# A change to a kernel

A Trainium2 kernel in Tile. Each change is traced through the code before it is run; then its result is given, and at the end why.

## The inputs

From the reference program:

~~~python
D_MODEL = 2048
BATCH = 1
SEQ = 256
DEPTH = 2
EPS = 1e-6
F32 = jnp.float32
N_GROUPS = 4
GROUP_WIDTH = D_MODEL // N_GROUPS
CHUNK = 64
GLA_HEADS = 4
GLA_DV = GROUP_WIDTH // GLA_HEADS
GLA_DK = GLA_DV // 2
GLA_GATE_RANK = 16
GLA_GATE_NORMALIZER = 16.0
RET_HEADS = 4
RET_DK = GROUP_WIDTH // RET_HEADS
RET_DV = GROUP_WIDTH // RET_HEADS
RET_ROT_BASE = 10000.0
SWA_Q_HEADS = 8
SWA_KV_HEADS = 2
SWA_HD = GROUP_WIDTH // SWA_Q_HEADS
WINDOW = 128
ROPE_THETA = 500000.0
ROPE_DIM = SWA_HD // 4
HG_HEADS = 4
HG_EXPAND = GROUP_WIDTH // HG_HEADS
HG_DV = GROUP_WIDTH // HG_HEADS
D_FF = ((8 * D_MODEL + 3 * 256 - 1) // (3 * 256)) * 256
IN_WIDTH = sum(IN_SPLITS)
kernel_name = "hymba_style_gla_ret_swa_hgrn2_adaln"
_drawn_inputs = setup_inputs
def setup_inputs(seed: int = 0) -> dict:
    key = jax.random.key(seed)
    ks = jax.random.split(key, 20)
    def nrm(k, shape, scale):
        return jax.random.normal(k, shape, F32) * scale
    return {
        "x": nrm(ks[0], (BATCH, SEQ, D_MODEL), 1.0),
        "c": nrm(ks[1], (BATCH, D_MODEL), 1.0),
        "positions": jnp.broadcast_to(jnp.arange(SEQ, dtype=jnp.int32), (BATCH, SEQ)),
        "w_ada": nrm(ks[2], (DEPTH, D_MODEL, 6 * D_MODEL), 0.5 * D_MODEL ** -0.5),
        "b_ada": nrm(ks[3], (DEPTH, 6 * D_MODEL), 0.02),
        "norm1_w": 1.0 + nrm(ks[4], (DEPTH, D_MODEL), 0.02),
        "w_in": nrm(ks[5], (DEPTH, D_MODEL, IN_WIDTH), D_MODEL ** -0.5),
        "gla_gate_w2": nrm(ks[6], (DEPTH, GLA_GATE_RANK, GLA_HEADS * GLA_DK), GLA_GATE_RANK ** -0.5),
        "gla_gate_b2": nrm(ks[7], (DEPTH, GLA_HEADS * GLA_DK), 0.1),
        "gla_norm_w": 1.0 + nrm(ks[8], (DEPTH, GLA_DV), 0.02),
        "swa_sinks": nrm(ks[9], (DEPTH, SWA_Q_HEADS), 0.5),
        "hgrn_lb": nrm(ks[10], (DEPTH, HG_HEADS * HG_EXPAND), 1.0),
        "hgrn_norm_w": 1.0 + nrm(ks[11], (DEPTH, HG_DV), 0.02),
        "w_out": nrm(ks[12], (DEPTH, D_MODEL, D_MODEL), D_MODEL ** -0.5),
        "norm2_w": 1.0 + nrm(ks[13], (DEPTH, D_MODEL), 0.02),
        "w_ffn_in": nrm(ks[14], (DEPTH, D_MODEL, 2 * D_FF), D_MODEL ** -0.5),
        "w_ffn_down": nrm(ks[15], (DEPTH, D_FF, D_MODEL), D_FF ** -0.5),
        "final_norm_w": 1.0 + nrm(ks[16], (D_MODEL,), 0.02),
    }
def setup_inputs(seed=0):
    import zlib
    import numpy as np
    out = dict(_drawn_inputs(seed))
    spreads = {}
    factors = {'norm1_w': 5.935,
     'gla_gate_b2': 8.0,
     'gla_norm_w': 8.0,
     'swa_sinks': 64.0,
     'hgrn_lb': 7.325,
     'hgrn_norm_w': 8.0,
     'norm2_w': 6.787,
     'final_norm_w': 8.41}
    for name, (base, spread) in spreads.items():
        noise = np.random.default_rng([zlib.crc32(name.encode()), seed]).standard_normal(out[name].shape)
        drawn = base * np.exp(spread * noise) if base else spread * noise
        out[name] = __import__('jax').numpy.asarray(drawn.astype(out[name].dtype))
    for name, factor in factors.items():
        out[name] = (out[name] * factor).astype(out[name].dtype)
    return out
~~~

## The kernel

This version passes the check below. Parts that the changes do not touch are left out, as marked.

~~~python
import math
from collections import deque
from contextlib import ExitStack
import numpy as np
import concourse.bass as bass
import concourse.tile as tile
from concourse import mybir
from concourse._compat import with_exitstack
F32 = mybir.dt.float32
F32R = mybir.dt.float32r
I32 = mybir.dt.int32
U8 = mybir.dt.uint8
AF = mybir.ActivationFunctionType
ALU = mybir.AluOpType
AX = mybir.AxisListType
P = 128
S = 256
NT = 2
D = 2048
KT = D // P
L = 2
DFF = 5632
EPS = 1e-6
HGC = 128.0 ** -0.5
TWO_PI = 2.0 * math.pi
MAGIC = 12582912.0
C1 = 6.28125
C2 = 2029.0 / 1048576.0
C3 = TWO_PI - C1 - C2
LA = 3
NRAW = 9
NBIG = 24
CF = {}
_o = 0
for _n, _w in (("swam", 256), ("ifr", 64), ("ifs", 8), ("D", 1024), ("lvm", 448), ("ident", 128)):
    CF[_n] = (_o, _o + _w)
    _o += _w
CF_W = _o
CF_K = CF["D"][0]
ROWS = {"n1": 0, "n2": 32, "lb": 64, "b2": 72}
NROWS = 76
def const_tables():
# ... lines 43 to 61 left out
    for lv in range(7):
        B = 1 << lv
# ... lines 64 to 68 left out
def decoder(ctx: ExitStack, tc: tile.TileContext, x_d, c_d, pos_d, w_ada, b_ada, n1_d, w_in, w2_d, b2_d,
# ... lines 70 to 72 left out
    PS = bass.MemoryType.PSUM
    con = ctx.enter_context(tc.tile_pool(name="con", bufs=1))
    big = ctx.enter_context(tc.tile_pool(name="big", bufs=NBIG))
    rawp = ctx.enter_context(tc.tile_pool(name="rawp", bufs=NRAW))
    hlp = ctx.enter_context(tc.tile_pool(name="hlp", bufs=LA + 1))
    two = ctx.enter_context(tc.tile_pool(name="two", bufs=6))
    sm = ctx.enter_context(tc.tile_pool(name="sm", bufs=4))
    dps = ctx.enter_context(tc.tile_pool(name="dps", bufs=4, space=PS))
    mps = ctx.enter_context(tc.tile_pool(name="mps", bufs=4, space=PS))
    cnt = [0]
    def nm(s):
        cnt[0] += 1
        return f"{s}{cnt[0]}"
    def T4(shape, dt=F32, n="t"):
        return big.tile(shape, dt, tag="T", name=nm(n))
    def T2(shape, dt=F32, n="u"):
        return two.tile(shape, dt, tag="U", name=nm(n))
    def SM(shape, n="s"):
        return sm.tile(shape, F32, tag="s%d" % int(np.prod(shape[1:])), name=nm(n))
    def MB(shape, n="m"):
        return mps.tile(shape, F32, tag="m", name=nm(n))
    def DB(n="d"):
        return dps.tile([P, 512], F32, tag="d", name=nm(n))
    V, A, G, TE = nc.vector, nc.scalar, nc.gpsimd, nc.tensor
    rowc = con.tile([KT, P], F32, name="rowc")
    nc.scalar.dma_start(rowc, c_d[0].rearrange("(r p) -> r p", p=P))
    identt = con.tile([P, P], F32, name="identt")
    nc.scalar.dma_start(identt, cf_d[:, CF["ident"][0]:CF["ident"][1]])
    ident = identt[:, :]
    rows = con.tile([NROWS, P], F32, name="rows")
    def load_rows(q, src, n):
        r = src.rearrange("l (r p) -> (l r) p", p=P)
        q.dma_start(rows[ROWS[n]:ROWS[n] + r.shape[0]], r)
    load_rows(nc.scalar, lb_d, "lb")
    load_rows(nc.scalar, n1_d, "n1")
    cf = con.tile([P, CF_K], F32, name="cf")
    cm = con.tile([P, 7, 64], U8, name="cm")
    swam = cf[:, CF["swam"][0]:CF["swam"][1]]
    xt = []
    for t in range(NT):
        x_t = con.tile([P, D], F32, name=f"x{t}")
        xt.append(x_t)
    posi = con.tile([P, NT], I32, name="posi")
    nwb = con.tile([P, L, 2, P], F32, name="nwb")
    sinks = con.tile([P, L, 8], F32, name="sinks")
    w2 = con.tile([16, L, S], F32, name="w2")
    def late_consts():
        lvm = T4([P, 448], n="lvm")
        nc.sync.dma_start(lvm, cf_d[:, CF["lvm"][0]:CF["lvm"][1]])
        G.tensor_copy(cm.rearrange("p l n -> p (l n)"), lvm)
        nc.sync.dma_start(w2, w2_d.rearrange("l r c -> r l c"))
        for l in range(L):
            nc.sync.dma_start(nwb[:, l, 0, :], gnw_d[l:l + 1, :].to_broadcast([P, P]))
            nc.sync.dma_start(nwb[:, l, 1, :], hnw_d[l:l + 1, :].to_broadcast([P, P]))
            nc.sync.dma_start(sinks[:, l, :], sink_d[l:l + 1, :].to_broadcast([P, 8]))
    ones = con.tile([P, 1], F32, name="ones")
    V.memset(ones, 1.0)
    ones_r = con.tile([P, P], F32R, name="ones_r")
    V.tensor_copy(ones_r, ones.to_broadcast([P, P]))
    eps = con.tile([P, 1], F32, name="eps")
    junk1 = con.tile([P, 1], F32, name="junk1")
    V.memset(eps, EPS)
    hpi = con.tile([P, 1], F32, name="hpi")
    V.memset(hpi, math.pi / 2)
    cond_ps = MB([P, KT])
    TE.transpose(cond_ps, rowc, ident[:KT, :KT])
    cond = con.tile([P, KT], F32, name="cond")
    A.activation(cond, cond_ps, AF.Silu)
    cols = con.tile([P, NROWS], F32, name="cols")
    lbt = con.tile([P, L, 4], F32, name="lbt")
    omt = con.tile([P, L, 4], F32, name="omt")
    def lower_bounds():
# ... lines 145 to 147 left out
        c0 = cols[:, ROWS["lb"]:ROWS["lb"] + 4]
# ... lines 149 to 162 left out
        V.tensor_tensor(out=lbt[:, 1], in0=lbt[:, 1], in1=e[:, 0], op=ALU.subtract)
        V.tensor_scalar(out=omt, in0=lbt, scalar1=-1.0, scalar2=1.0, op0=ALU.mult, op1=ALU.add)
    cosr = con.tile([P, NT, 64], F32, name="cosr")
    sinr = con.tile([P, NT, 64], F32, name="sinr")
    nsinr = con.tile([P, NT, 64], F32, name="nsinr")
    coss = con.tile([P, NT, 8], F32, name="coss")
    sins = con.tile([P, NT, 8], F32, name="sins")
    nsins = con.tile([P, NT, 8], F32, name="nsins")
    def trig():
        pf = SM([P, NT])
        V.tensor_copy(pf, posi)
        sets = []
        for n, fr, co, si, ns in ((64, "ifr", cosr, sinr, nsinr), (8, "ifs", coss, sins, nsins)):
            f = cf[:, CF[fr][0]:CF[fr][1]]
            ang = T2([P, NT, n], n="ang")
            for t in range(NT):
                V.tensor_scalar(out=ang[:, t], in0=f, scalar1=pf[:, t:t + 1], scalar2=None, op0=ALU.mult)
            kk = T2([P, NT, n], n="kk")
            V.tensor_scalar(out=kk, in0=ang, scalar1=1.0 / TWO_PI, scalar2=MAGIC, op0=ALU.mult, op1=ALU.add)
            V.tensor_scalar(out=kk, in0=kk, scalar1=-MAGIC, scalar2=None, op0=ALU.add)
            for cc in (C1, C2, C3):
                V.scalar_tensor_tensor(out=ang, in0=kk, scalar=-cc, in1=ang, op0=ALU.mult, op1=ALU.add)
            V.tensor_scalar(out=ang, in0=ang, scalar1=-3.1415925, scalar2=3.1415925, op0=ALU.max, op1=ALU.min)
            sets.append((ang, kk, co, si, ns))
            yield
        for ang, kk, co, si, ns in sets:
            A.activation(si, ang, AF.Sin)
            A.activation(kk, ang, AF.Abs)
            A.activation(co, kk, AF.Sin, scale=-1.0, bias=hpi)
        yield
        for _, _, _, si, ns in sets:
            V.tensor_scalar(out=ns, in0=si, scalar1=-1.0, scalar2=None, op0=ALU.mult)
    plan = deque()
    ready = deque()
    where = {}
    total = [0.0]
    def plan_block(W, r0, c0, w):
        plan.append((W, r0, c0, w))
        where[W.offset, W.shape, r0, c0] = total[0]
        total[0] += w / 256.0
    cur = [None]
    def split(src, hi, lo, act=False):
        if act:
            A.activation(hi, src, AF.Copy)
        else:
            V.tensor_copy(hi, src)
        V.tensor_tensor(out=lo, in0=src, in1=hi.bitcast(F32), op=ALU.subtract)
    def prepare():
        if cur[0] is None:
            cur[0] = [plan.popleft(), 0]
        (W, r0, c0, w), i = cur[0]
        key = (W.offset, r0, c0, w)
        raw = rawp.tile([P, 2, w], F32, tag="raw", name=nm("raw"))
        nc.sync.dma_start(raw, W[r0 + 2 * i * P:r0 + 2 * (i + 1) * P, c0:c0 + w].rearrange("(k p) n -> p k n", p=P))
        hi = hlp.tile([P, 2, w], F32R, tag="whi", name=nm("whi"))
        lo = hlp.tile([P, 2, w], F32R, tag="wlo", name=nm("wlo"))
        split(raw, hi, lo, act=True)
        ready.append((key, i, hi, lo))
        cur[0] = None if i else [cur[0][0], 1]
    def fill(n=LA):
        while len(ready) < n and (plan or cur[0] is not None):
            prepare()
    def next_piece(W, r0, c0, w, i, n=LA):
        fill(n)
        key, j, hi, lo = ready.popleft()
        assert key == (W.offset, r0, c0, w) and i == j, (key, j, r0, c0, w, i)
        return hi, lo
    bg = deque()
    pos = [0.0, 0.0]
    quiet = [False]
    urgent = deque()
    mixq = deque()
    later = []
    done = set()
    def require(*key):
        while key not in done:
            if later:
                later.pop(0)[2]()
            else:
                bg.popleft()[1]()
    def flush_bg():
        while bg:
            bg.popleft()[1]()
        while later:
            later.pop(0)[2]()
    def flush_urgent():
        while urgent:
            urgent.popleft()()
    def step_mix():
        while mixq:
            try:
                next(mixq[0])
                return True
            except StopIteration:
                mixq.popleft()
        return False
    def drain(n=0):
        while len(mixq) > n:
            step_mix()
    def pump(wt=1.0):
        for e in later:
            e[0] -= 1
        while later and later[0][0] <= 0:
            later.pop(0)[2]()
        pos[0] += wt
        if bg and not quiet[0]:
            pos[1] += wt * max((i + 1) / max(d - pos[0], 1.0) for i, (d, _) in enumerate(bg))
            while pos[1] >= 1.0 and bg:
                pos[1] -= 1.0
                bg.popleft()[1]()
        if urgent:
            urgent.popleft()()
        step_mix()
    def half():
        if len(mixq) > 1:
            step_mix()
    def block(hi4, lo4, W, r0, c0, w, ps, first, last):
        for i in range(2):
            wh, wl = next_piece(W, r0, c0, w, i)
            for kk in range(2):
                k = 2 * i + kk
                st, sp = first and k == 0, last and k == 3
                for t in range(NT):
                    xh = hi4[:, k, t * P:(t + 1) * P]
                    xl = lo4[:, k, t * P:(t + 1) * P]
                    o = ps[t][:, :w]
                    TE.matmul(o, xh, wh[:, kk], start=st, stop=False)
                    TE.matmul(o, xh, wl[:, kk], start=False, stop=False)
                    TE.matmul(o, xl, wh[:, kk], start=False, stop=sp)
                if kk == 0:
                    half()
            pump(w / 512.0)
    def blocks_by_token(bs, after):
        pcs = [[next_piece(W, r0, c0, w, i, 1) for i in range(2)] for _, _, W, r0, c0, w, _, _, _ in bs]
        for t in range(NT):
            for b, (hi4, lo4, W, r0, c0, w, ps, first, last) in enumerate(bs):
                o = ps[t][:, :w]
                for k in range(4):
                    wh, wl = pcs[b][k // 2]
                    xh = hi4[:, k, t * P:(t + 1) * P]
                    xl = lo4[:, k, t * P:(t + 1) * P]
                    TE.matmul(o, xh, wh[:, k % 2], start=first and k == 0, stop=False)
                    TE.matmul(o, xh, wl[:, k % 2], start=False, stop=False)
                    TE.matmul(o, xl, wh[:, k % 2], start=False, stop=last and k == 3)
                    if k < 3 and (t, b, k) in after:
                        after[t, b, k]()
                if (t, b) in after:
                    after[t, b]()
        pos[0] += 2 * len(bs)
        for e in later:
            e[0] -= 2 * len(bs)
    def block_T(hi4, lo4, W, r0, c0, ps, first, last):
        for i in range(2):
            wh, wl = next_piece(W, r0, c0, 512, i)
            for kk in range(2):
                k = 2 * i + kk
                st, sp = first and k == 0, last and k == 3
                for f in range(4):
                    o = ps[f // 2][:, (f % 2) * S:(f % 2 + 1) * S]
                    a = wh[:, kk, f * P:(f + 1) * P]
                    b = wl[:, kk, f * P:(f + 1) * P]
                    TE.matmul(o, a, hi4[:, k], start=st and f % 2 == 0, stop=False, skip_group_check=True)
                    TE.matmul(o, b, hi4[:, k], start=False, stop=False, skip_group_check=True)
                    TE.matmul(o, a, lo4[:, k], start=False, stop=sp and f % 2 == 1, skip_group_check=True)
                if kk == 0:
                    half()
            pump()
    def ada(l, c0, pair, finish, defer, dl):
        st = {}
        w = 512 if pair else 1024
        np_ = 1024 // w
        def unit(k):
            if k == 0:
                st["a"] = T4([P, np_, w], n="acc")
                G.memset(st["a"], 0.0)
                for j in range(np_):
                    nc.gpsimd.dma_start(st["a"][0:1, j, :], b_ada[l:l + 1, c0 + j * D:c0 + j * D + w])
            raw = rawp.tile([P, np_, w], F32, tag="raw", name=nm("raw"))
            rows_ = w_ada[l, k * P:(k + 1) * P, :]
            if pair:
                src = rows_[:, c0 - c0 % D:c0 - c0 % D + 2 * D]
                nc.sync.dma_start(raw, src.rearrange("p (j n) -> p j n", j=2)[:, :, c0 % D:c0 % D + w])
            else:
                nc.sync.dma_start(raw[:, 0], rows_[:, c0:c0 + w])
            V.scalar_tensor_tensor(out=st["a"], in0=raw, scalar=cond[:, k:k + 1], in1=st["a"], op0=ALU.mult,
                                   op1=ALU.add)
            if k == KT - 1:
                if defer is None:
                    fill()
                    finish(st["a"])
                elif defer:
                    later.append([defer, None, lambda: finish(st["a"])])
                else:
                    finish(st["a"])
        for k in range(KT):
            bg.append((dl, lambda k=k: unit(k)))
    def ada_pair(l, which, g, dl, defer=6):
        base = 0 if which == 1 else 6144
        sv, av = colv[l, "s%d" % which], colv[l, "a%d" % which]
        r = ROWS["n1" if which == 1 else "n2"] + 16 * l
        def fin(acc):
            if defer:
                later.append([3, ("c", l, which, g), lambda: reduce_(acc)])
            else:
                reduce_(acc)
        def reduce_(a):
            ps = MB([P, 2, 4])
            for j in range(2):
                for f in range(4):
                    TE.matmul(ps[:, j, f:f + 1], a[:, j, f * P:(f + 1) * P], ones,
                              start=j + f == 0, stop=j + f == 4, skip_group_check=True)
            done.add(("c", l, which, g))
            c = slice(4 * g, 4 * g + 4)
            V.tensor_copy(sv[:, c], ps[:, 0])
            V.scalar_tensor_tensor(out=av[:, c], in0=ps[:, 1], scalar=1.0, in1=cols[:, r + 4 * g:r + 4 * g + 4],
                                   op0=ALU.add, op1=ALU.mult)
        ada(l, base + 512 * g, True, fin, defer, dl)
    gates = {}
    def ada_gate(l, which, h, dl):
        def fin(acc):
            hls = []
            def parts():
                for j in range(2):
                    ah, al = T2([P, 512], F32R, n="ah"), T2([P, 512], F32R, n="al")
                    split(acc[:, 0, j * 512:(j + 1) * 512], ah, al, act=True)
                    hls.append((ah, al))
            def bcast():
                gt = T4([P, 1024], n="gate")
                for j in range(2):
                    ps = MB([P, 512])
                    TE.matmul(ps, ones_r, hls[j][0], start=True, stop=False)
                    TE.matmul(ps, ones_r, hls[j][1], start=False, stop=True)
                    A.activation(gt[:, j * 512:(j + 1) * 512], ps, AF.Copy)
                gates[l, which, h] = gt
                done.add(("g", l, which, h))
            later.append([2, None, parts])
            later.append([3, ("g", l, which, h), bcast])
        ada(l, (4096 if which == 1 else 10240) + h * 1024, False, fin, 6, dl)
    ssq = con.tile([P, NT, 4], F32, name="ssq")
    def ssq_part(t, c):
        junk = T2([P, 512], n="junk")
        A.activation(junk, xt[t][:, c * 512:(c + 1) * 512], AF.Square, accum_out=ssq[:, t, c:c + 1])
    rstd = {}
    def get_rstd(t):
        s = SM([P, 1], n="rstd")
        V.tensor_reduce(s, ssq[:, t], AX.X, ALU.add)
        A.activation(s, s, AF.Sqrt, scale=1.0 / D, bias=eps)
        V.reciprocal(s, s)
        rstd[t] = s
    def scaled(c, t):
        x_s = T2([P, 512], n="xs")
        V.tensor_scalar(out=x_s, in0=xt[t][:, c * 512:(c + 1) * 512], scalar1=rstd[t], scalar2=None, op0=ALU.mult)
        return x_s
    def norm_first(t):
        get_rstd(t)
        return scaled(0, t)
    def norm_steps(av, sv, his, los, xs, by_token=True):
        if by_token:
            hi = T4([P, 4, S], F32R, n="hTh")
            lo = T4([P, 4, S], F32R, n="hTl")
            his.append(hi)
            los.append(lo)
            for t in range(NT):
                ps = MB([P, 4, P])
                for k in range(4):
                    TE.transpose(ps[:, k], xs[t][:, k * P:(k + 1) * P], ident)
                h = T2([P, 4, P], n="h")
                for k in range(4):
                    A.activation(h[:, k], ps[:, k], AF.Identity, scale=av[:, k:k + 1], bias=sv[:, k:k + 1])
                split(h, hi[:, :, t * P:(t + 1) * P], lo[:, :, t * P:(t + 1) * P])
                yield
            xs = [scaled(1, t) for t in range(NT)]
        for c in range(1 if by_token else 0, 4):
            hi = T4([P, 4, S], F32R, n="hTh")
            lo = T4([P, 4, S], F32R, n="hTl")
            pss = []
            for k2 in range(2):
                ps = MB([P, 2, S])
                for kk in range(2):
                    for t in range(NT):
                        q = (2 * k2 + kk) * P
                        TE.transpose(ps[:, kk, t * P:(t + 1) * P], xs[t][:, q:q + P], ident)
                pss.append(ps)
            if 0 < c < 3:
                xs = [scaled(c + 1, t) for t in range(NT)]
            for k2 in range(2):
                h = T2([P, 2, S], n="h")
                for kk in range(2):
                    k = c * 4 + 2 * k2 + kk
                    A.activation(h[:, kk], pss[k2][:, kk], AF.Identity, scale=av[:, k:k + 1], bias=sv[:, k:k + 1])
                split(h, hi[:, 2 * k2:2 * k2 + 2], lo[:, 2 * k2:2 * k2 + 2])
            his.append(hi)
            los.append(lo)
            if c == 0:
                fill()
                xs = [scaled(c + 1, t) for t in range(NT)]
            yield
    def to_mixed(y, mt, t):
        ps = MB([P, 4, P])
        for h in range(4):
            TE.transpose(ps[:, h], y[:, h * P:(h + 1) * P], ident)
        return lambda: split(ps, mt[0][:, :, t * P:(t + 1) * P], mt[1][:, :, t * P:(t + 1) * P], act=True)
    def head_norm(o, gs, mt, t):
        sq = T2([P, 512], n="sq")
        ss = SM([P, 4])
        for h in range(4):
# ... lines 469 to 471 left out
        V.reciprocal(ss, ss)
        y = T2([P, 512], n="y")
        for h in range(4):
            V.scalar_tensor_tensor(out=y[:, h * P:(h + 1) * P], in0=o[:, h * P:(h + 1) * P], scalar=ss[:, h:h + 1],
# ... lines 476 to 498 left out
    def gated(qT, kT, Pf, nft, v, gs, mt, work):
        hpf = 4 // nft
        F = nft * S
        Sx, kds, At = work
        q2 = qT.rearrange("p f t -> p (f t)")
        k2 = kT.rearrange("p f t -> p (f t)")
# ... lines 505 to 527 left out
        def halves(ap, B):
            r = ap.rearrange("p (n two b) -> p n two b", two=2, b=B)
            return r[:, :, 0, :], r[:, :, 1, :]
        prev = None
        for lv in range(7):
            B = 1 << lv
# ... lines 534 to 573 left out
            def prev(ps=ps, lv=lv, B=B):
                al, ar = halves(At.rearrange("p h t i -> p (h t i)"), B)
                n = 64 // B
                V.copy_predicated(ar.rearrange("p (g n) b -> p g n b", n=n),
                                  cm[:, lv].rearrange("p (n b) -> p n b", b=B).unsqueeze(1).to_broadcast([P, 8, n, B]),
                                  ps.rearrange("p (g n b) -> p g n b", n=n, b=B))
# ... lines 580 to 593 left out
        ps = MB([P, 4, P])
# ... lines 595 to 599 left out
        def o_of(t):
            o = MB([P, 512], n="o")
            for hd in range(4):
                cs = slice(hd * P, (hd + 1) * P)
                if t == 1:
                    TE.matmul(o[:, cs], Ax[:, hd], v[:, 0, cs], start=True, stop=False)
                TE.matmul(o[:, cs], At[:, hd, t], v[:, t, cs], start=t == 0, stop=True)
            return o
        yield from finish_heads(o_of, gs, mt)
    def gated_work(nft, Sx=None):
        Sx = T4([P, nft * S], n="Sx") if Sx is None else Sx
        kds = [T4([P, 4, S], n="kd") for _ in range(2)]
        for kd in kds:
            G.memset(kd, 0.0)
        G.memset(Sx, 1.0)
        return Sx, kds, T4([P, 4, NT, P], n="A")
    def gate_evac(ps, gs, l, which, n0, n):
        def one(t):
            A.activation(gs[:, t, n0:n0 + n], ps[t][:, 0:n], AF.Silu)
            if which is not None:
                g = gs[:, t, n0:n0 + n].rearrange("p (h d) -> p h d", d=P)
                G.tensor_tensor(out=g, in0=g, in1=nwb[:, l, which, :].unsqueeze(1).to_broadcast([P, n // P, P]),
                                op=ALU.mult)
        for t in range(NT):
            urgent.append(lambda t=t: one(t))
    def copy_evac(ps, v, n0=0, n=512):
        for t in range(NT):
            urgent.append(lambda t=t: A.activation(v[:, t], ps[t][:, n0:n0 + n], AF.Copy))
    def start_mix(make):
        urgent.append(lambda: mixq.append(make()))
    def chunk(act, W, c0, w, ps):
        for g in range(4):
            block(act[0][g], act[1][g], W, g * 512, c0, w, ps, g == 0, g == 3)
        flush_urgent()
    def mixed_tiles():
        return T4([P, 4, S], F32R, n="mh"), T4([P, 4, S], F32R, n="ml")
    def gla_mix(l, r0, qT, kT, v, gs, mt):
        def mix():
            both = T4([P, 2, 2, S], n="gs")
            Pf = both[:, 1]
            work = gated_work(2, both[:, 0].rearrange("p f t -> p (f t)"))
            yield
            rT_ps = MB([16, S])
            for t in range(NT):
                TE.transpose(rT_ps[:, t * P:(t + 1) * P], r0[:, t], ident)
            rT = con.tile([16, S], F32, tag="rT", name=nm("rT"))
            A.activation(rT, rT_ps, AF.Copy)
            yield
            z = MB([P, 2, S])
            for f in range(2):
                TE.matmul(z[:, f], w2[:, l, f * P:(f + 1) * P], rT, start=True, stop=True)
            zz = T2([P, 2, S], n="zz")
            for f in range(2):
                b = cols[:, ROWS["b2"] + 2 * l + f:ROWS["b2"] + 2 * l + f + 1]
# ... lines 654 to 665 left out
    def gla(act, l):
        W = w_in[l]
        ps = [DB() for _ in range(2)]
# ... lines 669 to 684 left out
        r0 = SM([P, NT, 16], n="r0")
# ... lines 686 to 691 left out
    def rotate(ps, co, si, ns, nh, half, dst, width):
        src = ps.rearrange("p (h d) -> p h d", d=width)
        n = 2 * half
        tmp = T2([P, nh, n], n="rt")
        V.tensor_tensor(out=tmp[:, :, 0:half], in0=src[:, :, half:n], in1=ns.unsqueeze(1).to_broadcast([P, nh, half]),
                        op=ALU.mult)
        V.tensor_tensor(out=tmp[:, :, half:n], in0=src[:, :, 0:half], in1=si.unsqueeze(1).to_broadcast([P, nh, half]),
                        op=ALU.mult)
        for b in range(2):
            V.tensor_tensor(out=dst[:, :, b * half:(b + 1) * half], in0=src[:, :, b * half:(b + 1) * half],
                            in1=co.unsqueeze(1).to_broadcast([P, nh, half]), op=ALU.mult)
        G.tensor_tensor(out=dst[:, :, 0:n], in0=dst[:, :, 0:n], in1=tmp, op=ALU.add)
    def transposed(dst, src_of):
        pss = []
        for hh in range(2):
            ps = MB([P, 2, S])
            for h in range(2):
                for t in range(NT):
                    TE.transpose(ps[:, h, t * P:(t + 1) * P], src_of(2 * hh + h, t), ident)
            pss.append(ps)
        yield
        for hh in range(2):
            A.activation(dst[:, 2 * hh:2 * hh + 2], pss[hh], AF.Copy)
    def retn(act, l):
        W = w_in[l]
        rot = []
        for c0 in (1552, 2064):
# ... lines 719 to 730 left out
        def mix_a():
            for r, d in zip(rot, (qT, kT)):
                yield from transposed(d, lambda h, t, r=r: r[:, t, h])
                yield
# ... lines 735 to 759 left out
            def o_of(t):
                o = MB([P, 512], n="o")
                for h in range(4):
                    cs = slice(h * P, (h + 1) * P)
                    TE.matmul(o[:, cs], S0[:, h, t * P:(t + 1) * P], v[:, 0, cs], start=True, stop=t == 0)
                    if t == 1:
                        TE.matmul(o[:, cs], S1[:, h], v[:, 1, cs], start=False, stop=True)
                return o
# ... lines 768 to 770 left out
    def swa(act, l):
        W = w_in[l]
        ps = [DB() for _ in range(NT)]
        chunk(act, W, 3600, 512, ps)
        qr = T4([P, NT, 8, 64], n="sq")
        def evq(t):
            A.activation(qr[:, t, :, 16:64], ps[t].rearrange("p (h d) -> p h d", d=64)[:, :, 16:64], AF.Copy)
            rotate(ps[t], coss[:, t], sins[:, t], nsins[:, t], 8, 8, qr[:, t], 64)
# ... lines 779 to 785 left out
        def evk(t):
            A.activation(v[:, t], ps2[t][:, P:2 * P], AF.Copy)
            kq = ps2[t][:, 0:P]
            d0 = kr[:, t, :, 0, 0:64]
            A.activation(d0[:, :, 16:64], kq.rearrange("p (h d) -> p h d", d=64)[:, :, 16:64], AF.Copy)
            rotate(kq, coss[:, t], sins[:, t], nsins[:, t], 2, 8, d0, 64)
            G.tensor_copy(kr[:, t, :, 1, 64:128], d0)
# ... lines 793 to 795 left out
        def mix():
# ... lines 797 to 801 left out
            for t in range(NT):
# ... lines 803 to 806 left out
                def at(h):
                    return sc[h // hpt][:, h % hpt]
                def scores(b):
                    pq = MB([P, per, nk])
                    for u in range(per):
                        h = b * per + u
                        TE.matmul(pq[:, u], qT[:, h // 2, t * P:(t + 1) * P], kT[:, (h // 4) * 2 + h % 2, 0:nk],
                                  start=True, stop=True)
                    return pq
                def masked(b, pq):
                    h = b * per
                    V.scalar_tensor_tensor(out=sc[h // hpt][:, h % hpt:h % hpt + per], in0=pq, scalar=0.125,
                                           in1=swam[:, S - nk:S].unsqueeze(1).to_broadcast([P, per, nk]),
                                           op0=ALU.mult, op1=ALU.add)
# ... lines 821 to 840 left out
                def trans(b):
                    pt = MB([P, per, t + 1, P])
                    for u in range(per):
                        for kt in range(t + 1):
                            TE.transpose(pt[:, u, kt], at(b * per + u)[:, kt * P:(kt + 1) * P], ident)
                    return pt
                def pv(b, pT):
                    for u in range(per):
                        h = b * per + u
                        for kt in range(t + 1):
                            TE.matmul(o[:, h * 64:(h + 1) * 64], pT[:, u, kt], v[:, kt, (h // 4) * 64:(h // 4 + 1) * 64],
                                      start=kt == 0, stop=kt == t)
# ... lines 853 to 866 left out
                yield
                y = T2([P, 512], n="y")
                V.tensor_tensor(out=y.rearrange("p (h d) -> p h d", d=64), in0=o.rearrange("p (h d) -> p h d", d=64),
                                in1=ls.unsqueeze(2).to_broadcast([P, 8, 64]), op=ALU.mult)
# ... lines 871 to 875 left out
        return mt
    def add_x(ps, t, c, sq, key):
        cs = slice(c * 512, (c + 1) * 512)
        tmp = T2([P, 512], n="tmp")
        gt = gates[key + (c // 2,)][:, (c % 2) * 512:(c % 2 + 1) * 512]
        V.tensor_tensor(out=tmp, in0=ps, in1=gt, op=ALU.mult)
        V.tensor_tensor(out=xt[t][:, cs], in0=xt[t][:, cs], in1=tmp, op=ALU.add)
        if sq:
            ssq_part(t, c)
        if fnw:
            x_c = xt[t][:, cs]
            V.tensor_tensor(out=x_c, in0=x_c, in1=fnw[c // 2][:, (c % 2) * 512:(c % 2 + 1) * 512], op=ALU.mult)
    fnw = []
    colv = {}
    for l in range(L):
        for wh in ("s1", "a1", "s2", "a2"):
            colv[l, wh] = con.tile([P, KT], F32, name=f"{wh}_{l}")
    FIRST = ((4368, 512), (4880, 512), (5392, 512), (5904, 512), (0, 512), (512, 512), (1024, 256), (1280, 272))
    HG = (5392, 4368, 4880)
    WO = ((3, 1536), (0, 0), (2, 1024), (1, 512))
    PIECES = ((0, 4), (4, 4), (8, 3))
    for l in range(L):
        if l == 0:
            for g in range(4):
                for c0, w in FIRST:
                    plan_block(w_in[l], g * 512, c0, w)
        else:
            for g in range(4):
                for c0 in HG:
                    plan_block(w_in[l], g * 512, c0, 512)
            for c0, w in FIRST[3:]:
                for g in range(4):
                    plan_block(w_in[l], g * 512, c0, w)
        for c0, w in ((3600, 512), (4112, 256),
                      (1552, 512), (2064, 512), (2576, 512), (3088, 512)):
            for g in range(4):
                plan_block(w_in[l], g * 512, c0, w)
        for cp in range(2):
            for ci in range(2):
                for _, r in WO[:3]:
                    plan_block(w_out[l], r, (2 * cp + ci) * 512, 512)
            for ci in range(2):
                plan_block(w_out[l], WO[3][1], (2 * cp + ci) * 512, 512)
        for f0, n in PIECES:
            cs = list(range(f0, f0 + n))
            if f0 == 0:
                for g in range(4):
                    plan_block(w_fi[l], g * 512, 0, 512)
                    plan_block(w_fi[l], g * 512, DFF, 512)
                cs = cs[1:]
            for c in cs:
                for base in (0, DFF):
                    for g in range(4):
                        plan_block(w_fi[l], g * 512, base + c * 512, 512)
            for c in range(4):
                for i in range(n):
                    plan_block(w_fd[l], (f0 + i) * 512, c * 512, 512)
    def tail_hg(l, pq, pf, qT, Pf, kT):
        def ev_q(i):
            A.activation(qT[:, 2 * i:2 * i + 2], pq[i].rearrange("p (f t) -> p f t", f=2), AF.Silu)
        def ev_f(i):
            A.activation(Pf[:, 2 * i:2 * i + 2], pf[i].rearrange("p (f t) -> p f t", f=2), AF.Sigmoid)
        def ev_k(i):
            for h in (2 * i, 2 * i + 1):
                V.tensor_scalar(out=Pf[:, h], in0=Pf[:, h], scalar1=omt[:, l, h:h + 1], scalar2=lbt[:, l, h:h + 1],
                                op0=ALU.mult, op1=ALU.add)
            V.tensor_scalar(out=kT[:, 2 * i:2 * i + 2], in0=Pf[:, 2 * i:2 * i + 2], scalar1=1.0, scalar2=-HGC,
                            op0=ALU.subtract, op1=ALU.mult)
        return ev_q, ev_f, ev_k
    def hg_tiles():
        return T4([P, 4, S], n="hq"), T4([P, 4, S], n="hf"), T4([P, 4, S], n="hk"), T4([P, NT, 512], n="hv")
    def hgrn(act, nsteps, l):
        W = w_in[l]
        pq = [DB() for _ in range(2)]
        pf = [DB() for _ in range(2)]
# ... lines 951 to 982 left out
    def first_groups(act, nsteps, l, per_group):
        W = w_in[l]
        pq = [DB() for _ in range(2)]
        pf = [DB() for _ in range(2)]
        qT, Pf, kT, v = hg_tiles()
        ev_q, ev_f, ev_k = tail_hg(l, pq, pf, qT, Pf, kT)
        gs = T4([P, NT, 512], n="hg")
        qk = T4([P, 4, S], n="gqk")
        av = T4([P, NT, 512], n="gv")
        ag = T4([P, NT, 512], n="gg")
        r0 = SM([P, NT, 16], n="r0")
        def add_to(dst, ps, g, post=None):
            if g == 0:
                A.activation(dst, ps, AF.Copy)
            else:
                V.tensor_tensor(out=dst, in0=ps, in1=dst, op=ALU.add)
            if g == 3 and post:
                post(dst)
        def scale_q(d):
            A.activation(d, d, AF.Copy, scale=0.125)
        def gated_silu(which, n):
            def f(d):
                A.activation(d, d, AF.Silu)
                d3 = d.rearrange("p (h d) -> p h d", d=P)
                G.tensor_tensor(out=d3, in0=d3, in1=nwb[:, l, which, :].unsqueeze(1).to_broadcast([P, n // P, P]),
                                op=ALU.mult)
            return f
        work = gated_work(4)
        mtg, mta = mixed_tiles(), mixed_tiles()
        for g in range(4):
            if g == 0:
                per_group(0)
                next(nsteps)
                for _ in range(2):
                    bg.popleft()[1]()
            else:
                per_group(g)
                next(nsteps)
            hi, lo = act[0][g], act[1][g]
            block_T(hi, lo, W, g * 512, 4368, pq, g == 0, g == 3)
            if g == 3:
                for i in range(2):
                    urgent.append(lambda i=i: ev_q(i))
            block_T(hi, lo, W, g * 512, 4880, pf, g == 0, g == 3)
            if g == 3:
                for i in range(2):
                    urgent.append(lambda i=i: ev_f(i))
            for c0, w in FIRST[2:]:
                while len(urgent) > 2:
                    urgent.popleft()()
                ps = [MB([P, 512]) for _ in range(2)]
                if c0 == 0:
                    block_T(hi, lo, W, g * 512, c0, ps, True, True)
                else:
                    block(hi, lo, W, g * 512, c0, w, ps, True, True)
                for t in range(NT):
                    d, post = {5392: (v[:, t], None), 5904: (gs[:, t], gated_silu(1, 512)),
                               0: (qk[:, 2 * t:2 * t + 2], None if t else scale_q), 512: (av[:, t], None),
                               1024: (ag[:, t, 0:256], gated_silu(0, 256)), 1280: (ag[:, t, 256:512], gated_silu(0, 256))}[c0]
                    src = ps[t][:, 0:min(w, 512)]
                    if c0 == 0:
                        src = src.rearrange("p (f t) -> p f t", f=2)
                    if c0 == 1280:
                        src = ps[t][:, 0:256]
                        urgent.append(lambda t=t, ps=ps, g=g: add_to(r0[:, t], ps[t][:, 256:272], g))
                    urgent.append(lambda d=d, src=src, g=g, post=post: add_to(d, src, g, post))
                if g == 3 and c0 == 5392:
                    for i in range(2):
                        urgent.append(lambda i=i: ev_k(i))
                if g == 3 and c0 == 0:
                    start_mix(lambda: gated(qT, kT, Pf, 4, v, gs, mtg, work))
            flush_urgent()
        start_mix(gla_mix(l, r0, qk[:, 0:2], qk[:, 2:4], av, ag, mta))
        return mtg, mta
    def at(W, r0, c0):
        return where[W.offset, W.shape, r0, c0]
    for g in range(4):
        ada_pair(0, 1, g, at(w_in[0], g * 512, 4368), 0 if g else None)
    for l in range(L):
        if l:
            for g in range(4):
                ada_pair(l, 1, g, at(w_in[l], max(g - 1, 0) * 512, 5392) - (12 if g else 14))
        for h in range(2):
            ada_gate(l, 1, h, at(w_out[l], WO[3][1], 0) - 10)
# ... lines 1067 to 1070 left out
    def setup():
        yield from lower_bounds()
        yield
        for t in range(NT):
            for c in range(4):
                ssq_part(t, c)
            yield
        for t in range(NT):
            xs.append(norm_first(t))
        yield
        yield from trig()
    his, los, xs = [], [], []
    prep = setup()
    for k in range(KT):
        bg.popleft()[1]()
        if k == 0:
            load_rows(nc.gpsimd, n2_d, "n2")
            load_rows(nc.gpsimd, b2_d, "b2")
            nc.gpsimd.dma_start(posi, pos_d[0].rearrange("(t p) -> p t", p=P))
            nc.gpsimd.dma_start(cf, cf_d[:, 0:CF_K])
        if k < NT:
            nc.sync.dma_start(xt[k], x_d[0, k * P:(k + 1) * P, :])
        if k >= 2:
            next(prep, None)
    nsteps = norm_steps(colv[0, "a1"], colv[0, "s1"], his, los, xs, False)
    def last_blocks(bs, adds, key, nsteps, xs):
        def added(t, b):
            if t == 0 and b == 0:
                flush_urgent()
            if t and b == 0 and nsteps is not None:
                fill(1)
            for ps, c, bb in adds:
                if bb == b:
                    add_x(ps[t], t, c, t == 0 or b > 0, key)
                elif t and bb < b:
                    ssq_part(t, c)
            if b == len(bs) - 1:
                if xs is None:
                    get_rstd(t)
                    put_out(t)
                else:
                    if t:
                        fill()
                    xs.append(norm_first(t))
        after = {(t, b): lambda t=t, b=b: added(t, b) for t in range(NT) for b in range(len(bs))}
        if nsteps is not None:
            def first():
                next(nsteps)
                fill()
            after[1, 1, 1] = first
        blocks_by_token(bs, after)
    def put_out(t):
        for c in range(4):
            y = xt[t][:, c * 512:(c + 1) * 512]
            if c % 2:
                A.activation(y, y, AF.Copy, scale=rstd[t])
            else:
                V.tensor_scalar(out=y, in0=y, scalar1=rstd[t], scalar2=None, op0=ALU.mult)
            nc.sync.dma_start(out_d[0, t * P:(t + 1) * P, c * 512:(c + 1) * 512], y)
    for l in range(L):
        act = (his, los)
        if l == 0:
            def per_group(g):
                require("c", 0, 1, g)
                if g == 1:
                    late_consts()
            m3, m0 = first_groups(act, nsteps, l, per_group)
        else:
            m3 = hgrn(act, nsteps, l)
            m0 = gla(act, l)
        m2 = swa(act, l)
# ... lines 1142 to 1144 left out
        for cp in range(2):
            pss = []
            for ci in range(2):
                c = cp * 2 + ci
                while len(urgent) > 2 - 2 * ci:
                    urgent.popleft()()
                pss.append([DB() for _ in range(NT)])
                for i, (gi, r) in enumerate(WO[:3]):
                    if cp == 1 and ci == 1:
                        quiet[0] = quiet[0] or i >= 2
                        if i == 0:
                            A.activation(junk1, eps, AF.Sqrt)
                    if cp == 0 and ci == 0 and gi == 2:
                        drain(1)
                    block(mts[gi][0], mts[gi][1], w_out[l], r, c * 512, 512, pss[ci], i == 0, False)
            if cp == 0:
                drain()
# ... lines 1162 to 1179 left out
        for f0, npc in PIECES:
            ah, al = [], []
            for c in range(f0, f0 + npc):
# ... lines 1183 to 1185 left out
                def silu(pg=pg, sg=sg):
                    for t in range(NT):
                        s_ = T2([P, 512], n="sg")
                        A.activation(s_, pg[t], AF.Silu)
                        sg.append(s_)
                if c == 0:
                    def next_group(l=l):
                        require("c", l, 2, 1)
                        next(nsteps)
# ... lines 1195 to 1210 left out
                lo = T4([P, 4, S], F32R, n="al")
                def act_steps(pu=pu, sg=sg, hi=hi, lo=lo):
                    V.tensor_tensor(out=sg[0], in0=pu[0], in1=sg[0], op=ALU.mult)
                    yield
                    V.tensor_tensor(out=sg[1], in0=pu[1], in1=sg[1], op=ALU.mult)
                    f0_ = to_mixed(sg[0], (hi, lo), 0)
                    yield
                    f0_()
                    f1_ = to_mixed(sg[1], (hi, lo), 1)
                    yield
                    f1_()
# ... lines 1222 to 1244 left out
                        nsteps = norm_steps(colv[l + 1, "a1"], colv[l + 1, "s1"], his, los, xs)
# ... lines 1246 to 1259 left out
_INS = ["x", "c", "positions", "w_ada", "b_ada", "norm1_w", "w_in", "gla_gate_w2", "gla_gate_b2", "gla_norm_w",
        "swa_sinks", "hgrn_lb", "hgrn_norm_w", "w_out", "norm2_w", "w_ffn_in", "w_ffn_down", "final_norm_w"]
def kernel(**inputs):
# ... lines 1263 to 1270 left out
    for n, a in arrays.items():
        args.append(nc.dram_tensor(n, a.shape, mybir.dt.from_np(a.dtype), kind="ExternalInput").ap())
    args.append(nc.dram_tensor("out_0_dram", (1, S, D), F32, kind="ExternalOutput").ap())
# ... lines 1274 to 1278 left out
~~~

## The check

Each version is built for the chip and then run in the instruction-level simulator with its race detector on. The run must end, and the outputs must be finite and agree with the reference within bounds. A version can fail by a data race, a semaphore race, a deadlock, NaN or inf, wrong values, a read of memory that it has not written, or a refusal by the build. The simulator fills memory that was never written with NaN and refuses most reads of bytes that still belong to an earlier tile. Tile gives a tile its slot at its first write; tiles of one tag take their slots in the order in which the code first writes them, while other ready work may be reordered; a deadlock over slots is found when the kernel is built.

## Change 1, to the kernel above

~~~diff
--- before.py
+++ after.py
@@ -196,8 +196,11 @@
     ready = deque()
     where = {}
     total = [0.0]
-    def plan_block(W, r0, c0, w):
+    whole_pieces = set()
+    def plan_block(W, r0, c0, w, whole=()):
         plan.append((W, r0, c0, w))
+        for i in whole:
+            whole_pieces.add((W.offset, W.shape, r0, c0, i))
         where[W.offset, W.shape, r0, c0] = total[0]
         total[0] += w / 256.0
     cur = [None]
@@ -212,12 +215,16 @@
             cur[0] = [plan.popleft(), 0]
         (W, r0, c0, w), i = cur[0]
         key = (W.offset, r0, c0, w)
+        whole = (W.offset, W.shape, r0, c0, i) in whole_pieces
         raw = rawp.tile([P, 2, w], F32, tag="raw", name=nm("raw"))
         nc.sync.dma_start(raw, W[r0 + 2 * i * P:r0 + 2 * (i + 1) * P, c0:c0 + w].rearrange("(k p) n -> p k n", p=P))
-        hi = hlp.tile([P, 2, w], F32R, tag="whi", name=nm("whi"))
-        lo = hlp.tile([P, 2, w], F32R, tag="wlo", name=nm("wlo"))
-        split(raw, hi, lo, act=True)
-        ready.append((key, i, hi, lo))
+        if whole:
+            ready.append((key, i, raw, None))
+        else:
+            hi = hlp.tile([P, 2, w], F32R, tag="whi", name=nm("whi"))
+            lo = hlp.tile([P, 2, w], F32R, tag="wlo", name=nm("wlo"))
+            split(raw, hi, lo, act=True)
+            ready.append((key, i, hi, lo))
         cur[0] = None if i else [cur[0][0], 1]
     def fill(n=LA):
         while len(ready) < n and (plan or cur[0] is not None):
@@ -276,16 +283,19 @@
     def half():
         if len(mixq) > 1:
             step_mix()
-    def block(hi4, lo4, W, r0, c0, w, ps, first, last):
+    def block(hi4, lo4, W, r0, c0, w, ps, first, last, hf4=None):
         for i in range(2):
             wh, wl = next_piece(W, r0, c0, w, i)
             for kk in range(2):
                 k = 2 * i + kk
                 st, sp = first and k == 0, last and k == 3
                 for t in range(NT):
+                    o = ps[t][:, :w]
+                    if wl is None:
+                        TE.matmul(o, hf4[:, k, t * P:(t + 1) * P], wh[:, kk], start=st, stop=sp)
+                        continue
                     xh = hi4[:, k, t * P:(t + 1) * P]
                     xl = lo4[:, k, t * P:(t + 1) * P]
-                    o = ps[t][:, :w]
                     TE.matmul(o, xh, wh[:, kk], start=st, stop=False)
                     TE.matmul(o, xh, wl[:, kk], start=False, stop=False)
                     TE.matmul(o, xl, wh[:, kk], start=False, stop=sp)
@@ -311,7 +321,7 @@
         pos[0] += 2 * len(bs)
         for e in later:
             e[0] -= 2 * len(bs)
-    def block_T(hi4, lo4, W, r0, c0, ps, first, last):
+    def block_T(hi4, lo4, W, r0, c0, ps, first, last, hf4=None):
         for i in range(2):
             wh, wl = next_piece(W, r0, c0, 512, i)
             for kk in range(2):
@@ -320,6 +330,10 @@
                 for f in range(4):
                     o = ps[f // 2][:, (f % 2) * S:(f % 2 + 1) * S]
                     a = wh[:, kk, f * P:(f + 1) * P]
+                    if wl is None:
+                        TE.matmul(o, a, hf4[:, k], start=st and f % 2 == 0, stop=sp and f % 2 == 1,
+                                  skip_group_check=True)
+                        continue
                     b = wl[:, kk, f * P:(f + 1) * P]
                     TE.matmul(o, a, hi4[:, k], start=st and f % 2 == 0, stop=False, skip_group_check=True)
                     TE.matmul(o, b, hi4[:, k], start=False, stop=False, skip_group_check=True)
@@ -416,7 +430,7 @@
     def norm_first(t):
         get_rstd(t)
         return scaled(0, t)
-    def norm_steps(av, sv, his, los, xs, by_token=True):
+    def norm_steps(av, sv, his, los, xs, by_token=True, hfs=None):
         if by_token:
             hi = T4([P, 4, S], F32R, n="hTh")
             lo = T4([P, 4, S], F32R, n="hTl")
@@ -445,8 +459,11 @@
                 pss.append(ps)
             if 0 < c < 3:
                 xs = [scaled(c + 1, t) for t in range(NT)]
+            if hfs is not None:
+                hf = T4([P, 4, S], n="hT")
+                hfs.append(hf)
             for k2 in range(2):
-                h = T2([P, 2, S], n="h")
+                h = T2([P, 2, S], n="h") if hfs is None else hf[:, 2 * k2:2 * k2 + 2]
                 for kk in range(2):
                     k = c * 4 + 2 * k2 + kk
                     A.activation(h[:, kk], pss[k2][:, kk], AF.Identity, scale=av[:, k:k + 1], bias=sv[:, k:k + 1])
@@ -629,7 +646,7 @@
         urgent.append(lambda: mixq.append(make()))
     def chunk(act, W, c0, w, ps):
         for g in range(4):
-            block(act[0][g], act[1][g], W, g * 512, c0, w, ps, g == 0, g == 3)
+            block(act[0][g], act[1][g], W, g * 512, c0, w, ps, g == 0, g == 3, act[2][g] if len(act) > 2 else None)
         flush_urgent()
     def mixed_tiles():
         return T4([P, 4, S], F32R, n="mh"), T4([P, 4, S], F32R, n="ml")
@@ -898,7 +915,7 @@
         if l == 0:
             for g in range(4):
                 for c0, w in FIRST:
-                    plan_block(w_in[l], g * 512, c0, w)
+                    plan_block(w_in[l], g * 512, c0, w, (0, 1) if c0 in (0, 4368, 4880) else ())
         else:
             for g in range(4):
                 for c0 in HG:
@@ -909,7 +926,7 @@
         for c0, w in ((3600, 512), (4112, 256),
                       (1552, 512), (2064, 512), (2576, 512), (3088, 512)):
             for g in range(4):
-                plan_block(w_in[l], g * 512, c0, w)
+                plan_block(w_in[l], g * 512, c0, w, () if l else (1,))
         for cp in range(2):
             for ci in range(2):
                 for _, r in WO[:3]:
@@ -1018,12 +1035,12 @@
             else:
                 per_group(g)
                 next(nsteps)
-            hi, lo = act[0][g], act[1][g]
-            block_T(hi, lo, W, g * 512, 4368, pq, g == 0, g == 3)
+            hi, lo, hf = act[0][g], act[1][g], act[2][g]
+            block_T(hi, lo, W, g * 512, 4368, pq, g == 0, g == 3, hf)
             if g == 3:
                 for i in range(2):
                     urgent.append(lambda i=i: ev_q(i))
-            block_T(hi, lo, W, g * 512, 4880, pf, g == 0, g == 3)
+            block_T(hi, lo, W, g * 512, 4880, pf, g == 0, g == 3, hf)
             if g == 3:
                 for i in range(2):
                     urgent.append(lambda i=i: ev_f(i))
@@ -1032,9 +1049,9 @@
                     urgent.popleft()()
                 ps = [MB([P, 512]) for _ in range(2)]
                 if c0 == 0:
-                    block_T(hi, lo, W, g * 512, c0, ps, True, True)
+                    block_T(hi, lo, W, g * 512, c0, ps, True, True, hf)
                 else:
-                    block(hi, lo, W, g * 512, c0, w, ps, True, True)
+                    block(hi, lo, W, g * 512, c0, w, ps, True, True, hf)
                 for t in range(NT):
                     d, post = {5392: (v[:, t], None), 5904: (gs[:, t], gated_silu(1, 512)),
                                0: (qk[:, 2 * t:2 * t + 2], None if t else scale_q), 512: (av[:, t], None),
@@ -1079,7 +1096,7 @@
             xs.append(norm_first(t))
         yield
         yield from trig()
-    his, los, xs = [], [], []
+    his, los, hfs, xs = [], [], [], []
     prep = setup()
     for k in range(KT):
         bg.popleft()[1]()
@@ -1092,7 +1109,7 @@
             nc.sync.dma_start(xt[k], x_d[0, k * P:(k + 1) * P, :])
         if k >= 2:
             next(prep, None)
-    nsteps = norm_steps(colv[0, "a1"], colv[0, "s1"], his, los, xs, False)
+    nsteps = norm_steps(colv[0, "a1"], colv[0, "s1"], his, los, xs, False, hfs)
     def last_blocks(bs, adds, key, nsteps, xs):
         def added(t, b):
             if t == 0 and b == 0:
@@ -1128,7 +1145,7 @@
                 V.tensor_scalar(out=y, in0=y, scalar1=rstd[t], scalar2=None, op0=ALU.mult)
             nc.sync.dma_start(out_d[0, t * P:(t + 1) * P, c * 512:(c + 1) * 512], y)
     for l in range(L):
-        act = (his, los)
+        act = (his, los) if l else (his, los, hfs)
         if l == 0:
             def per_group(g):
                 require("c", 0, 1, g)
~~~

### Trace

1. The diff, in order.
- `plan_block` gains `whole`, and a set keyed `(W.offset, W.shape, r0, c0, i)` is added.
- `prepare` queues `(key, i, raw, None)` for a whole piece. Tag `raw` has 9 slots; tags `whi` and `wlo` (4 each) are skipped.
- `block` and `block_T` gain `hf4` and, when `wl is None`, issue one fp32 matmul in place of three F32R ones.
- `norm_steps` gains `hfs`. Each c adds one `T4([P, 4, S])`, tag `T`, in place of two `T2` tiles `h`.
- `chunk` passes `act[2][g]` when it exists.
- The plan marks both pieces at c0 0, 4368 and 4880 in layer 0, and piece 1 of the six later w_in column ranges.
- `first_groups` passes `hf`; `act` in layer 0 is `(his, los, hfs)`.

2. Can a whole key match another weight? `w_in[0]`, `w_out[0]` and `w_fi[0]` may all have offset 0, but W.shape is in the key and their widths differ. `w_in[1]` has another offset. `blocks_by_token` unpacks `wh, wl` without a None branch, but `last_blocks` serves later projections, whose `plan_block` calls carry no `whole`. No collision.

3. Does every consumer of a whole piece have `hf4`? `first_groups` passes it in all four calls. The later ranges go through `chunk`, printed for 3600. The calls for 4112 and for `retn` lie in left-out lines, so nothing is claimed there.

4. Are the operands legal? `raw` is fp32 [P, 2, w], and `wh[:, kk]` is [128, w], w at most 512. The stationary operand `hf4[:, k, t*P:(t+1)*P]` is [128, 128] fp32. In `block_T`, `a` is [128, 128] and `hf4[:, k]` is [128, 256]; two f values fill one 2 KiB bank. Both operands of each matmul are fp32, in SBUF.

5. Are accumulation flags right? In `block_T` at k=0, f=0 starts and f=1 does not. The Trainium skill's PSUM page says first_mm clears bits over the whole bank, and a later matmul overwrites where bits are clear, so f=1 lands cleanly. In a mixed chunk, piece 0 (k=0,1) starts with F32R, and piece 1 (k=2,3) adds fp32 with `stop=sp` at k=3. Each k contributes once: as hi and lo products, or as one full product. Values hold.

6. Who writes `hf`? For k2=0,1 and kk=0,1, `A.activation(h[:, kk], ...)` writes `hf[:, 2*k2+kk]`, all four rows, and `split` then reads them. `hfs.append(hf)` comes before the writes, but the step ends before `first_groups` takes `act[2][g]`. `by_token` is False here, so c runs 0..3 and four entries exist. No unwritten read.

7. Raw slots: a whole piece keeps `raw` until its matmuls, not just its split. `fill` keeps at most 3 ready, against 9 slots; matmuls consume in plan order. This tag alone does not block.

8. Tag `T`, 24 slots of 4 KiB; `NBIG` is unchanged. How long do the four `hT` tiles live? The plan marks piece 1 of 3600 through 3088 in layer 0, so each `hfs[g]` is read until the last chunk of those, as are `his[g]` and `los[g]`. Twelve slots are held from g=3 to there, where eight were before.

9. Count at the start of `gated` in layer 0. `start_mix` is queued in g=3 after c0 == 0. Written by then and still needed:
- his, los, hfs: 12.
- hv, hg, gqk, gv, gg: 5, written since g=0; gqk, gv and gg are wanted by `gla_mix` later.
- hq, hf (Pf), hk: 3. `ev_q`, `ev_f` and `ev_k` precede in `urgent`, which is FIFO.
- Sx, kd, kd: 3, memset in `gated_work`.
That is 23. Tile `A` makes 24. Before the change: 20.

10. Is anything else of tag `T` live? `lvm` is released after its copy to `cm`. The four ada_pair accumulators of norm 1 are reduced by `require("c", 0, 1, g)`. Next in `bg` come the `ada_gate(0, 1, 0)` units, whose unit 0 does `G.memset(st["a"], 0.0)`.
Position: one group is 3600/256, about 14.06, so g=3 begins near 42. The gate deadline is 56.25 + 44 + 12 - 10, about 102. The rate is at least 32/60, about 0.53 per position. The mix starts near 52. Sixteen units at that rate last past 60; even at twice the rate, `finish` is deferred by 6 pumps and `parts` by 2 more. So the accumulator holds the 24th slot when `A` is first written, and `A` is the 25th tile.

11. Can `A` obtain a slot? The first write of `A` may be in left-out lines, but is no later than the printed `prev` of lv=0, which writes `ar`. At that point qT, kT and Pf should still serve levels 1..6 with Sx and the kds (bodies left out). v and gs serve the finish. gqk, gv and gg serve `gla_mix`, which is behind `gated` in `mixq`. The twelve activation tiles wait for chunks 3600 onward. Only the accumulator can free one.

12. Can the accumulator finish while `A` waits? Its remaining units need `raw` slots in code order, interleaved with pieces for c0 512, 1024 and 1280. Those pieces need MB tiles from the 4 of tag `m`, which the level products of `gated` also take in code order; each is held until its `prev` writes `At`. With `At` lacking a slot they are not released, and the block matmuls stop behind them. Then `whi`, `wlo` and `raw` fill, and the units behind them cannot load.
Past that point, `qr` is also tag `T` and comes behind `A`, so its two DB tiles stay held as well. The cycle is: `A` waits for the accumulator, the accumulator for raw, raw for matmuls, matmuls for MB, MB for `A`.

13. How firm is that? Up to about a dozen pieces can be buffered ahead of the stall, and the number of units left depends on a left-out deadline. The scheduler may finish the accumulator early. The demand of 25 is counted from printed lines; the closed cycle is likely, not forced.

14. The pressure recurs. In the `gla` mix: 12, mtg 2, qk/av/ag 3, its work 4, qr and kr 2, and a gate tile 1 make 24, where 20 stood before. Some of these release after the levels, so that may only delay.

15. Weighing: arithmetic, flags, keys and initialisation close. The one standing suspicion is tag `T`: four long-lived tiles added against a margin of three beyond 20 plus one accumulator. The forecast is a slot deadlock at build, with a real chance that reordering lets it through.

Verdict before the run: it deadlocks (chance of passing: 42 in 100).

### Result

The version deadlocked.

~~~text
DeadlockException: Deadlock detected!
Tile acc349_1678 (needed by I-1679, InstMemset from kernel.py::351) is waiting for a slot of tag 'T' of pool 'big' (bufs=24); all of that tag's slots are held by Sx57_290, acc280_1334, gg55_288, gqk53_286, gv54_287, hT147_689, hT220_1043, hT291_1392, hT69_313, hTh141_673, hTh214_1027, hTh287_1380, hTh65_301, hTl142_674, hTl215_1028, hTl288_1381, hTl66_302, hf49_282, hg52_285, hk50_283, hq48_281, hv51_284, kd58_291, kd59_292.
Tile whi359_1724 (needed by I-1726, InstActivation from kernel.py::209) is waiting for a slot of tag 'whi' of pool 'hlp' (bufs=4); all of that tag's slots are held by whi335_1607, whi339_1629, whi347_1662, whi353_1692.
Tile m344_1658 (needed by I-1666, InstMatmult from kernel.py::299) is waiting for a slot of tag 'm' of pool 'mps' (bufs=4); all of that tag's slots are held by m332_1603, m333_1604, m342_1648, m343_1653.
Tile raw375_1833 (needed by I-1834, InstDMACopy from kernel.py::360) is waiting for a slot of tag 'raw' of pool 'rawp' (bufs=9); all of that tag's slots are held by raw350_1681, raw352_1690, raw358_1722, raw361_1740, raw363_1749, raw367_1788, raw370_1806, raw371_1809, raw373_1815.
If the tiles on a line above must be live at the same time, raise bufs= for their tag or give some of them another tag.
  line 1291, in kernel: with tile.TileContext(nc) as tc:
~~~

## Trying a fix

Steps 8 to 10 found the fault: tag T's 24 slots are all held, by twelve hTh, hTl and hT tiles, eight hgrn and gla tiles, Sx57, kd58, kd59 and acc280. Here acc349 asks first. The repair must take the four hT tiles out of tag T.

~~~diff
--- before.py
+++ after.py
@@ -29,5 +29,5 @@
 C3 = TWO_PI - C1 - C2
 LA = 3
-NRAW = 9
+NRAW = 6
 NBIG = 24
 CF = {}
@@ -293,5 +293,5 @@
                     o = ps[t][:, :w]
                     if wl is None:
-                        TE.matmul(o, hf4[:, k, t * P:(t + 1) * P], wh[:, kk], start=st, stop=sp)
+                        TE.matmul(o, hf4[i][:, kk, t * P:(t + 1) * P], wh[:, kk], start=st, stop=sp)
                         continue
                     xh = hi4[:, k, t * P:(t + 1) * P]
@@ -332,5 +332,5 @@
                     a = wh[:, kk, f * P:(f + 1) * P]
                     if wl is None:
-                        TE.matmul(o, a, hf4[:, k], start=st and f % 2 == 0, stop=sp and f % 2 == 1,
+                        TE.matmul(o, a, hf4[i][:, kk], start=st and f % 2 == 0, stop=sp and f % 2 == 1,
                                   skip_group_check=True)
                         continue
@@ -461,8 +461,8 @@
                 xs = [scaled(c + 1, t) for t in range(NT)]
             if hfs is not None:
-                hf = T4([P, 4, S], n="hT")
+                hf = [con.tile([P, 2, S], F32, tag=tg, name=nm("hT")) for tg in ("hfa", "hfb%d" % c)]
                 hfs.append(hf)
             for k2 in range(2):
-                h = T2([P, 2, S], n="h") if hfs is None else hf[:, 2 * k2:2 * k2 + 2]
+                h = T2([P, 2, S], n="h") if hfs is None else hf[k2]
                 for kk in range(2):
                     k = c * 4 + 2 * k2 + kk
~~~

Tag T returns to the demand of the passing kernel. Rows 2 and 3 get four own 2 KiB slots; rows 0 and 1, read only inside their group, share one. That adds 10 KiB, and three fewer raw slots give back 12 KiB. The new risk is tag raw: three ready whole pieces, one in use and one gate load need five of six slots. Engine order, or left-out users of raw, could still close another cycle. Chance of passing: 77 in 100.

The patched version passed the check.

The run confirms that tag `T` closes without the `hT` tiles and that six raw slots suffice when the kernel is built; the patched version was not run on a chip. The patch cures the fault and keeps the whole change, and pays for the new slots with three `raw` slots (`NRAW = 6`). No run tested these hunks alone. "must take the four hT tiles out" is too strong: a larger `NBIG`, paid for elsewhere, could also supply slots.

## Why change 1 failed

Rule, from the message: a tile of tag `T` waits at its first write while all 24 slots hold live tiles.

The 25th tile is a second accumulator, not `A`. `bg` is first in, first out, so all sixteen units of the earlier accumulator come before the later one's `G.memset(st["a"], 0.0)`. The earlier one's finish is deferred (`later.append([defer, None, ...])` with 6, then `parts` 2 later), so its last reads come after that memset in the code. The message reports the full tag, but not what keeps those reads from being scheduled while acc349 waits; that part of the cycle runs through left-out lines.

Which reader holds each `m` tile is not named; likely two of them are products of `gated` whose results go to `A`, written after the memset.

Before the change, eight activation tiles, eight hgrn and gla tiles and three work tiles made 19. Two accumulators and `A` made that 22 of 24, and this margin protected the lines.

On a chip. The build stops while the instructions are being ordered, so no program exists and nothing reaches a chip.

The trace in hindsight. The forecast was right. Steps 8 and 9 decided it: 12 long-lived tiles, 23 in all, plus one accumulator.

Step 10 is false in "Sixteen units at that rate last past 60": the memset of acc349 follows them in `bg`, while `block` still serves layer 0's group 3, which ends at 56.25. "`A` is the 25th tile" is false: acc349 is; `A` comes after it.

Step 11, "Only the accumulator can free one", rests on left-out lines of `gated`. Step 12 is false in "Its remaining units need `raw` slots": none remain, only the deferred finish; the loads lacking `raw` are a later accumulator's.

The result settles step 13's doubt, whether the cycle closes. Step 14's later count of 24 goes back to 20 in the patched version, which has no `hT` tile in tag `T`.

To carry over. When a change keeps extra tiles live in a shared tag, count every live tile at the peak, including a second accumulator whose first write precedes the deferred reads of the one before it, and compare with the tag's `bufs`.
